# A change to a kernel

A Trainium2 kernel in raw Bass. Each change is traced through the code before it is run; then its result is given, and at the end why.

## The inputs

From the reference program:

~~~python
D_MODEL = 1024
BATCH = 1
SEQ = 512
DEPTH = 1
HEAD_DIM = 64
RWKV_HEADS = D_MODEL // HEAD_DIM
RWKV_WIDTH = RWKV_HEADS * HEAD_DIM
DECAY_LORA = 64
AAA_LORA = 64
GATE_LORA = 160
RWKV_COLS = 3 * RWKV_WIDTH + DECAY_LORA + AAA_LORA + GATE_LORA
GN_EPS = 64e-5
ATTN_PAIRS = ((128, 1), (512, 4), (2048, 16))
ATTN_GROUPS = 3
ATTN_HEADS_PER_GROUP = 4
ATTN_HEADS = ATTN_GROUPS * ATTN_HEADS_PER_GROUP
ATTN_WIDTH = ATTN_HEADS * HEAD_DIM
N_BRANCHES = 2
IN_COLS = RWKV_COLS + 3 * ATTN_WIDTH + N_BRANCHES * D_MODEL
D_FF = 2816
RMS_EPS = 1e-6
NEG_INF = -1e30
DEPTH_2 = 2
CTX_LEN = 256
GRID_W = 64
Q_BLOCK = 128
ROPE_THETA = 10000.0
EPS = 1e-6
MLA_HEADS = 6
MLA_Q_RANK = 256
MLA_KV_RANK = 128
MLA_NOPE = 64
MLA_ROPE = 32
MLA_V = 64
MLA_WIDTH = MLA_HEADS * MLA_V
GQA_HEADS = 6
GQA_KV_HEADS = 2
GQA_HEAD_DIM = 64
GQA_WIDTH = GQA_HEADS * GQA_HEAD_DIM
CONV_CH = 256
CONV_K = 31
MIX_WIDTH = MLA_WIDTH + GQA_WIDTH + CONV_CH
L_MLA_KV = 0
L_MLA_KR = L_MLA_KV + MLA_KV_RANK
def setup_inputs(seed=0):
    out = dict(first_inputs(seed))
    for name, value in second_inputs(seed + 1).items():
        if name != "x":
            out[name + "_2"] = value
    return out
def setup_inputs(seed=0):
    import zlib
    import numpy as np
    out = dict(_drawn_inputs(seed))
    spreads = {}
    factors = {'b_gate': 4.732,
     'rwkv_w2': 8.0,
     'rwkv_a0': 5.392,
     'rwkv_ln_b': 8.0,
     'attn_q_norm': 8.0,
     'attn_k_norm': 8.0,
     'ctx_2': 7.542,
     'c_ctx_2': 2.899,
     'norm_w_2': 8.0,
     'b_mod_2': 6.935,
     'mla_q_norm_2': 8.0,
     'mla_w_uq_2': 3.855,
     'mla_kv_norm_2': 8.0,
     'gqa_q_norm_2': 8.0,
     'gqa_k_norm_2': 8.0,
     'conv_dw_b_2': 8.0,
     'conv_ln_w_2': 8.0,
     'conv_ln_b_2': 8.0,
     'conv_pw_b_2': 8.0}
    for name, (base, spread) in spreads.items():
        noise = np.random.default_rng([zlib.crc32(name.encode()), seed]).standard_normal(out[name].shape)
        drawn = base * np.exp(spread * noise) if base else spread * noise
        out[name] = __import__('jax').numpy.asarray(drawn.astype(out[name].dtype))
    for name, factor in factors.items():
        out[name] = (out[name] * factor).astype(out[name].dtype)
    return out
~~~

## The kernel

This version passes the check below. Parts that the changes do not touch are left out, as marked.

~~~python
from contextlib import ExitStack
import numpy as np
import concourse.bass as bass
from concourse import mybir
F32 = mybir.dt.float32
F32R = mybir.dt.float32r
I32 = mybir.dt.int32
ACT = mybir.ActivationFunctionType
ALU = mybir.AluOpType
AX = mybir.AxisListType.X
P = 128
D = 1024
T = 512
TC = 256
TT = T + TC
KT = D // P
HD = 64
D_FF = 2816
FT = D_FF // P
# ... lines 20 to 27 left out
CHUNK = 64
# ... lines 29 to 33 left out
BLOCKS = T // P
# ... lines 35 to 43 left out
KB = TT // P
# ... lines 45 to 48 left out
FFN_OUT_LOOPS = KT // 2
# ... lines 50 to 60 left out
    out, at = {}, 0
# ... lines 62 to 75 left out
COL = columns()
def rope_tables(dim):
# ... lines 78 to 82 left out
    for d in range(dim):
        pos = (t // GRID_W if d < r else t % GRID_W).astype(np.float32)
        ang = pos * freqs[d % half]
        first = d % r < half
# ... lines 87 to 90 left out
def constant_arrays():
# ... lines 92 to 94 left out
    ones = np.ones((P, P), np.float32)
# ... lines 96 to 98 left out
    before = (s < c).astype(np.float32)
    upto = (s <= c).astype(np.float32)
    after = (s > c).astype(np.float32)
# ... lines 102 to 117 left out
    first = np.concatenate([square[:, 3 * P:], scan, masks], 1)
# ... lines 119 to 132 left out
MERGE_ORDER = (7, 5, 0, 1, 2, 3, 4, 6)
# ... lines 134 to 139 left out
class Steps:
    def __init__(self, counter, names, times=1):
        self.sem, self.base, self.names, self.times, self.next = counter.sem, counter.total, list(names), times, 0
# ... lines 143 to 145 left out
    def at(self, name, i=0):
        return self.sem, self.base + self.index[name] + 1 + i * len(self.names)
    def before(self, name, i):
        assert self.base + self.index[name] + 1 > len(self.names), "a wait below one"
        return self.sem, self.base + self.index[name] + 1 - len(self.names) + i * len(self.names)
    def last(self):
        return self.sem, self.base + len(self.names) * self.times
    def inc(self, name):
        assert self.names[self.next % len(self.names)] == name, (self.names[self.next % len(self.names)], name)
        self.next += 1
        return self.sem, 1
class Stage:
    def __init__(self, k, blocks, pe=(), act=(), dve=(), times=1):
        self.k, self.b0, self.times = k, k.blocks, times
        self.entry = {"pe": (k.pe.sem, k.pe.total), "act": (k.act.sem, k.act.total), "dve": (k.dve.sem, k.dve.total)}
        self.pe, self.act, self.dve = Steps(k.pe, pe, times), Steps(k.act, act, times), Steps(k.dve, dve, times)
        k.blocks += blocks * times
    def enter(self, eng, mine):
        for name, (sem, count) in self.entry.items():
            if count:
                eng.wait_ge(sem, count)
        if mine != "pe" and self.b0:
            eng.wait_ge(self.k.blocks_used, self.b0)
def block_kernel(nc, xT, ctxT, vec, square, first, levels, trig, lora, wstream, outT):
    nblocks = wstream.shape[0]
    with ExitStack() as ctx:
        sem = lambda name: ctx.enter_context(nc.semaphore(name))
        class K:
            pe, act, dve = Counter(sem("tensor_steps")), Counter(sem("scalar_steps")), Counter(sem("vector_steps"))
            blocks_used = sem("blocks_used")
            blocks = 0
# ... lines 177 to 185 left out
        at = [-(-nc.sbuf_base // 64) * 64]
# ... lines 187 to 194 left out
        VEC = fixed("VEC", [P, COL["total"]])
        SQC = fixed("SQC", [P, 3 * P])
# ... lines 197 to 199 left out
        at[0] = max(at[0], shared_at + 4 * SC["total"])
        TRIG = nc.alloc_sbuf_tensor_at("TRIG", [P, SC["total"]], F32, offset=shared_at)
        EPS = fixed("EPS", [P, 2])
# ... lines 203 to 206 left out
        ROOTN = fixed("ROOTN", [P, 2 * KB + 2])
        MX2, NM2, DEN2 = (fixed(n, [P, 4 * KB]) for n in ("MX2", "NM2", "DEN2"))
        at[0] = -(-at[0] // 64) * 64
# ... lines 210 to 223 left out
        bank = [psum[i // 2][:, i % 2, :] for i in range(8)]
        two_banks = [psum[i][:, :, :].rearrange("p a n -> p (a n)") for i in range(4)]
        col = lambda name, i=0, rows=slice(0, P): VEC[rows, bass.ds(COL[name] + i, 1)]
        eye, ones, heads = SQC[:, 0:P], SQC[:, P:2 * P], SQC[:, 2 * P:3 * P]
        def round_block(act, q, i=0, nb=0):
            act.wait_ge(raw_full[q % 2], 16 * (q // 2 + 1) + i * (8 * nb))
            if q >= 2:
                act.wait_ge(k.blocks_used, q - 1 + i * nb)
            act.activation(WHI[:, q % 2, :], RAW[:, q % 2, :], ACT.Copy).then_inc(rounded, 1)
        def tile_of(t, slot, u, m=P):
            return t[:, slot, u * P:u * P + m]
        def product(pe, out, slot, units, hi, lo, last, ready=None):
            mm = None
            for n, (u, kt) in enumerate(units):
                first, end = n == 0, n == len(units) - 1
# ... lines 239 to 247 left out
        def block_out(eng, q, i=0, nb=0):
            eng.wait_ge(k.blocks_used, q + 1 + i * nb)
        class Norm:
            def __init__(self, hf, *groups):
# ... lines 252 to 283 stand in the diff
                src = nm.hf[:, k_ % 4, 0:n]
                if shift:
                    ins = act.activation(hi(t), src, ACT.Identity, bias=shift(t))
                else:
                    ins = act.activation(hi(t), src, ACT.Copy)
                ins.then_inc(*st.act.inc(f"hi{g}_{t}"))
        def norm_vector(dve, nm):
# ... lines 291 to 296 stand in the diff
            def scaled(k_):
                g, t = nm.order[k_]
                x, n, hi, lo, gain, shift = nm.groups[g]
                if k_ >= 4:
                    dve.wait_ge(*st.dve.at("lo%d_%d" % nm.order[k_ - 4]))
# ... lines 302 to 305 left out
            for k_, (g, t) in enumerate(nm.order):
                x, n, hi, lo, gain, shift = nm.groups[g]
                dve.wait_ge(*st.act.at(f"hi{g}_{t}"))
                src, high = nm.hf[:, k_ % 4, 0:n], hi(t).bitcast(F32)
# ... lines 310 to 314 left out
                if k_ + 2 < len(nm.order):
                    scaled(k_ + 2)
        def plain_norm(gain):
            return Norm(HF, (lambda t: X[:, t, :], T, lambda t: HHI[:, t, :], lambda t: HLO[:, t, :], lambda t: col(gain, t), None))
# ... lines 319 to 331 stand in the diff
        HHI, HLO = fa("HHI", [P, KT, T], F32R), fa("HLO", [P, KT, T], F32R)
# ... lines 333 to 349 stand in the diff
                act.wait_ge(*st.dve.at(f"x{t}"))
# ... lines 351 to 364 stand in the diff
                if q % 2 == 0:
                    pe.wait_ge(*st.act.before(f"silu{q // 2}", i))
                else:
                    pe.wait_ge(*st.dve.before(f"lo{q // 2}", i))
                block_ready(pe, st.b0 + q, i, 4)
# ... lines 370 to 386 stand in the diff
            st = f.down
            pe.wait_ge(*f.up.dve.at("lo1", FT // 2 - 2))
            with pe.Fori(0, FFN_OUT_LOOPS) as i:
                q = 0
                for n in range(2):
                    pe.wait_ge(*st.dve.before(f"x{n}", i))
                    for m in range(FFN_OUT_PER_TILE):
                        units = [(u, UNITS * m + u) for u in range(UNITS) if UNITS * m + u < FT]
                        if m == FFN_OUT_PER_TILE - 1:
                            pe.wait_ge(*f.up.dve.last())
                        block_ready(pe, st.b0 + q, i, f.nb)
                        product(pe, bank[4 + n], (st.b0 + q) % 2, units, lambda t: GHI[:, t, :], lambda t: GLO[:, t, :],
                                (m == 0, m == FFN_OUT_PER_TILE - 1)).then_inc(k.blocks_used, 1)
                        q += 1
        def squares(act, st, parts, n, i):
            for c, (x, w) in enumerate(parts):
# ... lines 403 to 428 stand in the diff
            with act.Fori(0, FFN_OUT_LOOPS) as i:
                for q in range(f.nb):
                    round_block(act, st.b0 + q + 2, i, f.nb)
                    if (q + 1) % (f.nb // 2) == 0:
# ... lines 433 to 441 stand in the diff
                    block_out(dve, st.b0 + 2 * n, i, 4)
                    dve.tensor_tensor(gate, gate, FRSTD[:, :], ALU.mult).then_inc(*st.dve.inc(f"gate{n}"))
                    block_out(dve, st.b0 + 2 * n + 1, i, 4)
                    dve.tensor_tensor(up, up, FRSTD[:, :], ALU.mult).then_inc(*st.dve.inc(f"up{n}"))
                    dve.wait_ge(*st.act.at(f"silu{n}", i))
                    dve.wait_ge(*st.dve.at(f"up{n}", i))
                    dve.tensor_tensor(up, up, SILU[:, n, :], ALU.mult).then_inc(*st.dve.inc(f"mul{n}"))
                    dve.wait_ge(*st.act.at(f"hi{n}", i))
                    dve.tensor_tensor(GLO[:, i * 2 + n, :], up, GHI[:, i * 2 + n, :].bitcast(F32), ALU.subtract)\
# ... lines 451 to 466 stand in the diff
        LD = ra("LD", [P, 3, T])
        W3S = ra("W3S", [P, 2, 3 * P])
        KA1 = ra("KA1", [P, KT])
# ... lines 470 to 516 left out
        PER_LAYER = MODS // LAYERS
# ... lines 518 to 555 left out
        def paired_blocks(pe, b0, parts):
            block_ready(pe, b0)
            block_ready(pe, b0 + 1)
            for t in range(KT):
                for g, (norm, hi, lo, outs) in enumerate(parts):
                    pe.wait_ge(*norm.dve.at(f"lo{g}_{t}"))
# ... lines 562 to 610 left out
        def rwkv_tensor(pe, st):
# ... lines 612 to 616 left out
            unit = lambda t: lambda s, n: t[s, n * CHUNK:(n + 1) * CHUNK]
            wide = lambda lo, hi: lambda s, n: (lo if n < HALF else hi)[s, (n % HALF) * 2 * CHUNK:(n % HALF + 1) * 2 * CHUNK]
            mat = lambda t: lambda s, n: t[s, n, 0:CHUNK]
            with pe.Fori(0, PAIRS // 2) as i:
# ... lines 621 to 641 left out
                def streamed(q):
# ... lines 643 to 645 left out
                    slot, last = (st.b0 + b) % 2, KT - 1
# ... lines 647 to 676 left out
                def token_sums(name, p, src, *waits):
                    for w in waits:
                        pe.wait_ge(*w)
                    for b in range(BLOCKS):
                        mm = pe.matmul(SETS[p].B[0][:, 2 * b:2 * b + 2], src[:, b * P:(b + 1) * P], two_heads, start=True, stop=True)
                    mm.then_inc(*S.inc(f"{name}_{p}"))
                def spread(name, p, *waits):
# ... lines 684 to 935 left out
        def rwkv_vector(dve, st):
# ... lines 937 to 943 left out
            with dve.Fori(0, PAIRS // 2) as i:
# ... lines 945 to 1056 left out
                for l in range(LAYERS):
                    ms = slice(l * PER_LAYER, (l + 1) * PER_LAYER)
                    bias = VEC[:, bass.ds(COL[f"b_mod{l}"] + i * PER_LAYER, PER_LAYER)].rearrange("p (n o) -> p n o", o=1).to_broadcast([P, PER_LAYER, 2])
# ... lines 1060 to 1076 left out
        att_at.at = after_yh
        YBHI, YBLO = att_at("YBHI", [P, AT_TILES, T], F32R), att_at("YBLO", [P, AT_TILES, T], F32R)
        after_yb = att_at.at
        att_at.at = after_pairs
        SQA, VCH, RNA = (att_at(n, [P, 2, T]) for n in ("SQA", "VCH", "RNA"))
        att_at.at = after_pairs
# ... lines 1083 to 1090 left out
        att_at.at = pbuf_at
# ... lines 1092 to 1232 left out
        def attention_tensor(pe, st):
# ... lines 1234 to 1253 left out
            for u, (c, g, h) in enumerate(UNITS_AT):
# ... lines 1255 to 1269 left out
                for b, w in keys:
                    first = w == 1 and (width(g) == 1 or b == 0)
# ... lines 1272 to 1332 left out
        def attention_vector(dve, st):
# ... lines 1334 to 1375 left out
            for u, (c, g, h) in enumerate(UNITS_AT):
                sc = two_banks[u % 2]
                dve.wait_ge(*S.at(f"sc{u}"))
                if g == 0:
                    dve.tensor_tensor(sc[:, P:2 * P], sc[:, P:2 * P], mask(1, 1), ALU.add)
                    dve.tensor_tensor(four(sc)[:, 1:, :], four(sc)[:, 1:, :], mask(0, 2).rearrange("p (o n) -> p o n", o=1)
                                      .to_broadcast([P, BLOCKS - 1, 2 * P]), ALU.add).then_inc(*V.inc(f"mk{u}"))
                else:
                    dve.tensor_tensor(four(sc)[:, :, P:], four(sc)[:, :, P:], mask(g, 1).rearrange("p (o n) -> p o n", o=1)
                                      .to_broadcast([P, BLOCKS, P]), ALU.add).then_inc(*V.inc(f"mk{u}"))
                dve.wait_ge(*V.at(f"mk{u}"))
                if g == 0:
                    dve.tensor_reduce(MX[:, u, 0:1], sc[:, P:2 * P], AX, ALU.max)
                    dve.tensor_reduce(MX[:, u, 1:BLOCKS], four(sc)[:, 1:, :], AX, ALU.max).then_inc(*V.inc(f"mx{u}"))
                else:
                    dve.tensor_reduce(MX[:, u, :], four(sc)[:, :, P:], AX, ALU.max).then_inc(*V.inc(f"mx{u}"))
                dve.wait_ge(*V.at(f"mx{u}"))
                dve.tensor_scalar(NM[:, u, :], MX[:, u, :], -HD ** -0.5, None, ALU.mult).then_inc(*V.inc(f"nm{u}"))
# ... lines 1394 to 1419 left out
        def merge_tensor(pe, st):
# ... lines 1421 to 1423 left out
            before = {}
            for b, (q, n) in enumerate(merge_blocks()):
                if q in before:
                    pe.wait_ge(*(att.act.at(before[q]) if q == "ga" and before[q] == f"ga{MERGE_ORDER[0]}" else (A if q[0] == "g" else V).at(before[q])))
# ... lines 1428 to 1433 left out
        def merge_scalar(act, st):
            A, V = st.act, st.dve
            before = {"ga": f"ga{MERGE_ORDER[0]}"}
            for b, (q, n) in enumerate(merge_blocks()):
# ... lines 1438 to 1440 left out
                if b and q[0] == "g":
                    if q in before:
                        act.wait_ge(*V.at("p" + before[q][1:]))
                    before[q] = f"{q}{n}"
                    act.activation((G0 if q == "ga" else G1)[:, :], bank[MERGE_BANK[q]], ACT.Sigmoid,
                                   bias=col("b_gate", n + (KT if q == "gb" else 0))).then_inc(*A.inc(f"{q}{n}"))
                if q == "pb":
                    act.wait_ge(*V.at(f"sum{n}"))
                    act.activation(MHI[:, n, :], MF[:, :], ACT.Copy).then_inc(*A.inc(f"hi{n}"))
            act.wait_ge(*V.last())
# ... lines 1451 to 1453 left out
        def merge_vector(dve, st):
            A, V = st.act, st.dve
            st.enter(dve, "dve")
            for b, (q, n) in enumerate(merge_blocks()):
# ... lines 1458 to 1467 left out
                dve.tensor_tensor(MF[:, :], early_at(n) if n < EARLY else P0[:, :], P1[:, :], ALU.add).then_inc(*V.inc(f"sum{n}"))
                dve.wait_ge(*A.at(f"hi{n}"))
                dve.tensor_tensor(MLO[:, n, :], MF[:, :], MHI[:, n, :].bitcast(F32), ALU.subtract).then_inc(*V.inc(f"lo{n}"))
        def out_tensor(pe, f):
            st = f.pre
            st.enter(pe, "pe")
            for t in range(KT):
                if t >= 2:
                    pe.wait_ge(*st.dve.at(f"x{t - 2}"))
# ... lines 1477 to 1484 stand in the diff
            for t in range(KT):
# ... lines 1486 to 1491 stand in the diff
            for t in range(KT):
# ... lines 1493 to 1498 stand in the diff
                self.width = T if self.last else TT
                self.parts = [(0, T)] if self.last else [(0, T), (T, TC)]
                l0 = l * MOD_TILES
                self.gain = Stage(k, 0, (), (), ("gain",))
                self.norm = Norm(HFB, *[
# ... lines 1504 to 1508 left out
                self.gate = Stage(k, 2, (), ("gate0", "gate1"), (), GATE2_BLOCKS // 2)
                self.taps = Stage(k, 0, (), (), ["first0", "first1"])
                self.tap = Stage(k, 0, (), (), ["tap0", "tap1"], CONV_K - 2)
                self.tap_out = Stage(k, 0, (), (), ["conv0", "conv1"])
                pe, act, dve = self.small_steps()
# ... lines 1514 to 1523 stand in the diff
                return sum(n for _, n, _ in self.parts_of(t))
            NORMED = (("mq", (0, 1)), ("mkv", (2,)), ("gk", (4,)), ("gq0", (6,)), ("gq1", (7,)), ("gq2", (8,)))
            def win_plan(self):
                return {2: ["sum mq"], 3: ["sum mkv"], 5: ["sum gk"], 6: ["gv tokens", "swap gk"], 7: ["sum gq0"],
                        8: ["swap gq0", "sum gq1"], 9: ["swap gq1", "sum gq2"], 11: ["swap gq2"]}
# ... lines 1529 to 1565 left out
            def heads_steps(self):
# ... lines 1567 to 1569 left out
                def scored(j):
                    parts = ("l", "h") if us[2 * j][3] < BLOCKS else ("h",)
# ... lines 1572 to 1575 left out
                for j in range(n):
                    low = us[2 * j][3] < BLOCKS
                    parts = ("l", "h") if low else ("h",)
                    both = (2 * j, 2 * j + 1)
# ... lines 1580 to 1602 left out
        CQHI, CQLO = sa("CQHI", [P, 2, TT], F32R), sa("CQLO", [P, 2, TT], F32R)
# ... lines 1604 to 1634 left out
        SQ_SLOT = {0: 0, 1: 1, 2: 0, 4: 1, 6: 0, 7: 1, 8: 0}
# ... lines 1636 to 1677 left out
        def win_scalar(act, L):
# ... lines 1679 to 1681 left out
            for t, tile in enumerate(WIN2):
# ... lines 1683 to 1694 left out
                if t in SQ_SLOT:
                    before = [u for u in range(t) if SQ_SLOT.get(u) == SQ_SLOT[t]]
# ... lines 1697 to 1727 left out
        def win_vector(dve, L):
# ... lines 1729 to 1736 left out
            for t, tile in enumerate(WIN2):
                for s in L.win_plan().get(t, ()):
# ... lines 1739 to 1747 left out
                    if kind == "sum":
# ... lines 1749 to 1756 left out
                        if name in ("mq", "mkv"):
                            src, hi, lo = ((RW[:, 0:2, 0:w], CQHI[:, :, 0:w], CQLO[:, :, 0:w]) if name == "mq" else
# ... lines 1759 to 1830 left out
        def small_tensor(pe, L):
# ... lines 1832 to 1847 left out
            parts = [(at, w) for at, w in L.parts]
# ... lines 1849 to 1900 left out
        def small_scalar(act, L):
# ... lines 1902 to 1916 left out
            for i in range(2):
                for at, n, place_at in cp:
                    ins = act.activation(RW[:, i, at:at + n], CACC[:, i, place_at:place_at + n], ACT.Silu,
                                         scale=col(f"cln_w{l}", i), bias=col(f"cln_b{l}", i))
# ... lines 1921 to 1983 left out
        COLS = 2 * KB
# ... lines 1985 to 2047 left out
        def heads_scalar(act, L):
# ... lines 2049 to 2053 left out
            def exponent(u):
                kind, _, a, qb = us[u]
                act.wait_ge(*V.at(f"nm{u}"))
# ... lines 2057 to 2067 left out
            for j in range(n):
                for a in range(2):
                    exponent(2 * j + a)
                if us[2 * j][3] < BLOCKS:
                    for a in range(2):
# ... lines 2073 to 2075 left out
                        act.activation(PTS[:, a, 0:T], TURNED[a][:, 0:T], ACT.Copy).then_inc(*A.inc(f"pt{2 * j + a}"))
# ... lines 2077 to 2079 left out
        def heads_vector(dve, L):
# ... lines 2081 to 2085 left out
            def largest(u):
                kind, i, a, qb = us[u]
                lo, hi = part_cols(u)
                nm = NM2[:, u % COLS:u % COLS + 1]
                for z, c, cols in (("l", slice(0, T), lo), ("h", slice(T, TT), hi)):
                    if z == "h" or qb < BLOCKS:
                        dve.wait_ge(*S.at(f"sc{z}{u}"))
                        dve.tensor_reduce(MX2[:, cols], SCORES[a][:, c], AX, ALU.max).then_inc(*V.inc(f"mx{z}{u}"))
                dve.wait_ge(*V.at(f"mxh{u}"))
                if qb < BLOCKS:
                    dve.tensor_scalar(nm, MX2[:, lo], MX2[:, hi], -scale_of(kind), ALU.max, ALU.mult).then_inc(*V.inc(f"nm{u}"))
                else:
                    dve.tensor_scalar(nm, MX2[:, hi], -scale_of(kind), None, ALU.mult).then_inc(*V.inc(f"nm{u}"))
            def inverse(j):
                c, h = 2 * j % COLS, COLS + 2 * j % COLS
                dve.wait_ge(*A.at(f"exh{2 * j + 1}"))
                if us[2 * j][3] < BLOCKS:
                    dve.tensor_tensor(DEN2[:, c:c + 2], DEN2[:, c:c + 2], DEN2[:, h:h + 2], ALU.add).then_inc(*V.inc(f"dn{j}"))
                    dve.wait_ge(*V.at(f"dn{j}"))
                    h = c
                dve.reciprocal(DEN2[:, c:c + 2], DEN2[:, h:h + 2]).then_inc(*V.inc(f"ri{j}"))
# ... lines 2107 to 2120 left out
            def rest(j):
# ... lines 2122 to 2133 left out
            rest(n - 2)
            result(n - 1)
            rest(n - 1)
            R = L.rest
# ... lines 2138 to 2143 stand in the diff
            pe.wait_ge(*L.heads.dve.last())
            def rest_ready(u):
                if u >= 6:
                    pe.wait_ge(*L.rest.dve.at(f"lo{u}"))
            with pe.Fori(0, KT // 2) as i:
                for n in range(2):
                    pe.wait_ge(*st.dve.before(f"x{n}" if L.last else f"c{n}", i))
# ... lines 2151 to 2155 left out
        def out2_scalar(act, L):
            st = L.out
            full = KT // 2 - (1 if L.last else 0)
            with act.Fori(0, full) as i:
                for n in range(2):
                    round_block(act, st.b0 + n + 2, i, 2)
                    squares(act, st, L.sources, n, i)
            if L.last:
                round_block(act, st.b0 + KT)
                for n in range(2):
                    squares(act, st, L.sources, n, full)
# ... lines 2167 to 2197 stand in the diff
            for t in range(KT):
                dve.scalar_tensor_tensor(out=OUT[:, t, :], in0=X[:, t, :], scalar=col("final_norm", t), in1=bank[7],
                                         op0=ALU.mult, op1=ALU.mult).then_inc(*st.dve.inc(f"out{t}"))
        cond = Stage(k, 0, (), ("silu", "hi"), ("lo",))
        ffn1 = FFN("ffn1_norm", False)
        mix = plain_norm("mix_norm")
        lora_st = Stage(k, PRO_BLOCKS, (), [f"pb{c}" for c in range(LORA_BLOCKS + 1)] + ["tanh", "sig"] + [f"pb{c}" for c in range(LORA_BLOCKS + 1, PRO_BLOCKS)],
                        ("zero", "ka1", "d0", "o0", "d1", "o1", "d2", "o2"))
        pairs_st = Stage(k, LOOP_BLOCKS, rw_pe, rw_act, rw_dve, PAIRS // 2)
        att_in = Stage(k, ATT_BLOCKS, ain_pe, ain_act, ain_dve)
        att = Stage(k, 2 * EARLY, att_pe, att_act, att_dve)
        merge = Stage(k, len(merge_blocks()), (), merge_act, merge_dve)
        ffn2 = FFN("ffn2_norm", True)
# ... lines 2211 to 2217 stand in the diff
        def _(sp):
            sp.dma_start(VEC[:, :], vec).then_inc(vec_in, 16)
            sp.dma_start(X[:, 0, :], xT[:, 0, :]).then_inc(x_in[0], 16)
# ... lines 2221 to 2227 left out
            sp.dma_start(FCC[:, :], first).then_inc(first_in, 16)
# ... lines 2229 to 2233 left out
            for z in range(4):
                sp.wait_ge(*final.dve.at(f"out{2 * z + 1}"))
# ... lines 2236 to 2238 left out
        def _(pool):
            pool.memset(EPS[:, 0:1], RMS_EPS).then_inc(filled, 1)
            pool.memset(EPS[:, 1:2], GN_EPS).then_inc(filled, 1)
# ... lines 2242 to 2248 left out
                        .then_inc(split, 1)
        @block.tensor
        def _(pe):
# ... lines 2252 to 2258 stand in the diff
            attention_tensor(pe, att)
            merge_tensor(pe, merge)
# ... lines 2261 to 2268 stand in the diff
                heads_tensor(pe, L)
                out2_tensor(pe, L)
            final_tensor(pe, final)
        @block.scalar
        def _(act):
# ... lines 2274 to 2276 left out
            act.activation(CS[:, :, :], c2, ACT.Silu).then_inc(*cond.act.inc("silu"))
            act.wait_ge(*cond.act.at("silu"))
            act.activation(CHL[:, :, 0:2], CS[:, :, :], ACT.Copy).then_inc(*cond.act.inc("hi"))
            round_block(act, 0)
            for t in range(KT):
# ... lines 2282 to 2287 stand in the diff
            rwkv_scalar(act, pairs_st)
            attention_in_scalar(act, att_in)
            attention_scalar(act, att)
            merge_scalar(act, merge)
            out_scalar(act, ffn2)
# ... lines 2293 to 2301 left out
            final_scalar(act, final)
        @block.vector
        def _(dve):
            dve.wait_ge(vec_in, 16)
            dve.wait_ge(*cond.act.at("hi"))
# ... lines 2307 to 2312 stand in the diff
            norm_vector(dve, mix)
            lora_vector(dve, lora_st)
            rwkv_vector(dve, pairs_st)
# ... lines 2316 to 2354 left out
def stream(a):
    def ffn(n):
        w = a[f"ffn{n}_w_in"][0]
        gate, up, down = blocks_of(w[:, :D_FF]), blocks_of(w[:, D_FF:]), blocks_of(a[f"ffn{n}_w_out"][0])
# ... lines 2359 to 2370 left out
    for n in range(PAIRS // 2):
        kinds = {"M": iter([t for m in mods for t in m[n * per:(n + 1) * per]]), "S": iter(two[n + 1])}
# ... lines 2373 to 2394 left out
def second_layer(a, l):
    w = a["w_in_2"][l]
    cut = np.cumsum([0, MLA_Q_RANK, MLA_KV_RANK, MLA_ROPE, GQA_KV * HD, GQA_KV * HD, GQA_HEADS * HD, 2 * CONV_CH, D])
    mq, mkv, kr, gk, gv, gq, conv, gate = (w[:, cut[i]:cut[i + 1]] for i in range(8))
# ... lines 2399 to 2403 left out
    gate = np.concatenate([gate[:, :g0], heads_in_order(gate[:, g0:g1], 1), gate[:, g1:]], 1)
# ... lines 2405 to 2464 left out
def layout(a):
    square, first, levels, second = constant_arrays()
# ... lines 2467 to 2476 left out
    ins = [nc.dram_tensor(f"in_{name}", v.shape, mybir.dt.from_np(v.dtype), kind="ExternalInput").ap() for name, v in arrays.items()]
# ... lines 2478 to 2481 left out
~~~

## The check

Each version is built for the chip and then run in the instruction-level simulator with its race detector on. The run must end, and the outputs must be finite and agree with the reference within bounds. A version can fail by a data race, a semaphore race, a deadlock, NaN or inf, wrong values, a read of memory that it has not written, or a refusal by the build. The simulator fills memory that was never written with NaN and refuses most reads of bytes that still belong to an earlier tile.

## Change 1, to the kernel above

~~~diff
--- before.py
+++ after.py
@@ -252,32 +252,47 @@
                 self.hf, self.groups = hf, groups
                 self.blocks = [(g, b) for g, grp in enumerate(groups) for b in range(grp[1] // P)]
                 self.order = [(g, t) for t in range(KT) for g in range(len(groups))]
-                dve = ["rstd"] + [f"h{g}_{t}" for g, t in self.order[:2]]
+                dve = ["first", "both", "rstd"] + [f"h{g}_{t}" for g, t in self.order[:2]]
                 for k_, (g, t) in enumerate(self.order):
                     dve += [f"lo{g}_{t}"] + [f"h{g2}_{t2}" for g2, t2 in self.order[k_ + 2:k_ + 3]]
                 self.st = Stage(k, 0, ("sum", "spread"), ["table", "std"] + [f"hi{g}_{t}" for g, t in self.order], dve)
-        def token_sums(pe, blocks, out):
+        def token_sums(pe, blocks, out, src):
             for m, (g, b) in enumerate(blocks):
-                mm = pe.matmul(out[:, 2 * m:2 * m + 2], SQSUM[g][:, b * P:(b + 1) * P], ones[:, 0:2], start=True, stop=True)
+                mm = pe.matmul(out[:, 2 * m:2 * m + 2], src[g][:, b * P:(b + 1) * P], ones[:, 0:2], start=True, stop=True)
             return mm
+        def late_sums(pe, st, blocks, out, before):
+            parts = [g for g, b in blocks if b == 0]
+            i = before.dve.times - 1
+            for g in parts:
+                pe.wait_ge(*before.dve.at(f"{'ab'[g]}1", i))
+            token_sums(pe, blocks, out, SQSUM)
+            for g in parts:
+                pe.wait_ge(*before.act.at(f"{'sc'[g]}q1", i))
+            token_sums(pe, blocks, out[:, 2 * KB:], [t[:, 1, :] for t in SQT]).then_inc(*st.pe.inc("sum"))
+        def both_sums(dve, st, w, out):
+            dve.wait_ge(*st.pe.at("sum"))
+            dve.tensor_copy(ROOTN[:, 0:w], out[:, 0:w]).then_inc(*st.dve.inc("first"))
+            dve.wait_ge(*st.dve.at("first"))
+            dve.tensor_tensor(ROOTN[:, 0:w], ROOTN[:, 0:w], out[:, 2 * KB:2 * KB + w], ALU.add).then_inc(*st.dve.inc("both"))
         def spread_roots(pe, blocks):
             for m, (g, b) in enumerate(blocks):
                 mm = pe.matmul(bank[7 - g][:, b * P:(b + 1) * P], ROOTN[:, 2 * m:2 * m + 1].to_broadcast([P, P]), eye, start=True, stop=True)
             return mm
         def token_roots(act, blocks, sums):
+            sums = ROOTN if sums is None else sums
             return act.activation(ROOTN[:, 0:2 * len(blocks)], sums[:, 0:2 * len(blocks)], ACT.Sqrt, scale=1.0 / D, bias=EPS[:, 0:1])
-        def norm_tensor(pe, nm):
+        def norm_tensor(pe, nm, before):
             st = nm.st
+            late_sums(pe, st, nm.blocks, bank[3], before)
             st.enter(pe, "pe")
-            token_sums(pe, nm.blocks, bank[5]).then_inc(*st.pe.inc("sum"))
             pe.wait_ge(*st.dve.at("rstd"))
             spread_roots(pe, nm.blocks).then_inc(*st.pe.inc("spread"))
         def norm_scalar(act, nm):
             st = nm.st
             act.activation(ROOTN[:, 2 * KB:], EPS[:, 0:2], ACT.Sqrt).then_inc(*st.act.inc("table"))
             st.enter(act, "act")
-            act.wait_ge(*st.pe.at("sum"))
-            token_roots(act, nm.blocks, bank[5]).then_inc(*st.act.inc("std"))
+            act.wait_ge(*st.dve.at("both"))
+            token_roots(act, nm.blocks, None).then_inc(*st.act.inc("std"))
             for k_, (g, t) in enumerate(nm.order):
                 x, n, hi, lo, gain, shift = nm.groups[g]
                 act.wait_ge(*st.dve.at(f"h{g}_{t}"))
@@ -291,6 +306,7 @@
             st = nm.st
             st.enter(dve, "dve")
             w = 2 * len(nm.blocks)
+            both_sums(dve, st, w, bank[3])
             dve.wait_ge(*st.act.at("std"))
             dve.reciprocal(ROOTN[:, 0:w], ROOTN[:, 0:w]).then_inc(*st.dve.inc("rstd"))
             dve.wait_ge(*st.pe.at("spread"))
@@ -319,13 +335,14 @@
         class FFN:
             def __init__(self, norm_col, updates):
                 self.gain, self.updates = norm_col, updates
-                self.pre = Stage(k, KT if updates else 0, [f"sum{t}" for t in range(KT)], [f"{n}{t}" for t in range(KT) for n in ("hi", "sq")] + ["std"],
-                                 [f"{n}{t}" for t in range(KT) for n in (["x"] if updates else []) + ["lo"]] + ["rstd"])
+                names = lambda *kinds: [f"{n}{t}" for t in range(KT) for n in kinds]
+                self.pre = Stage(k, KT if updates else 0, ("sum", "spread"), (names("hi", "sq") if updates else names("hi") + names("sq")) + ["table", "std", "rstd"],
+                                 (names("x", "lo", "add") if updates else names("lo") + names("add")) + ["root"])
                 self.up = Stage(k, 4, (), ("silu0", "hi0", "silu1", "hi1"), ("gate0", "up0", "mul0", "lo0", "gate1", "up1", "mul1", "lo1"), FT // 2)
                 self.nb = 2 * FFN_OUT_PER_TILE
                 self.parts = [(X, T)] + ([(XC, TC)] if updates else [])
                 self.down = Stage(k, self.nb, (), [f"{n}{z}" for z in range(2) for n in ("sq", "cq")[:len(self.parts)]],
-                                  [f"{n}{z}" for z in range(2) for n in ("x", "a", "b")[:1 + len(self.parts)]], FFN_OUT_LOOPS)
+                                  [f"{n}{z}" for z in range(2) for n in ("a", "b")[:len(self.parts)] + ("x",)], FFN_OUT_LOOPS)
         xc_at = (arena - 4 * KT * TC) // 64 * 64
         XC = place("XC", [P, KT, TC], xc_at)
         fa = Area(0)
@@ -333,17 +350,13 @@
         after_h = fa.at
         GHI, GLO = fa("GHI", [P, FT, T], F32R), fa("GLO", [P, FT, T], F32R)
         SILU = fa("SILU", [P, 2, T])
-        FSTD, FRSTD = fa("FSTD", [P, T]), fa("FRSTD", [P, T])
+        SUMF, FRSTD = fa("SUMF", [P, T]), fa("FRSTD", [P, T])
         upper = fa.at
         SQT = [fa("SQX", [P, 2, T]), fa("SQCTX", [P, 2, TC])]
         SQSUM = [fa("SUMX", [P, T]), fa("SUMCTX", [P, TC])]
         assert fa.at <= xc_at
         na = Area(after_h)
         SQ4, HF = na("SQ4", [P, 4, T]), na("HF", [P, 4, T])
-        def square_sum(pe, f, t):
-            st = f.pre
-            pe.wait_ge(*st.act.at(f"sq{t}"))
-            pe.matmul(bank[7], ones, SQ4[:, t % 4, :], start=t == 0, stop=t == KT - 1).then_inc(*st.pe.inc(f"sum{t}"))
         def gained_scalar(act, f, t):
             st = f.pre
             if f.updates:
@@ -351,14 +364,25 @@
             else:
                 act.wait_ge(x_in[t], 16)
             act.activation(HHI[:, t, :], X[:, t, :], ACT.Copy, scale=col(f.gain, t)).then_inc(*st.act.inc(f"hi{t}"))
+        def squared_scalar(act, f, t):
+            st = f.pre
             if t >= 4:
-                act.wait_ge(*st.pe.at(f"sum{t - 4}"))
+                act.wait_ge(*st.dve.at(f"add{t - 4}"))
             act.activation(SQ4[:, t % 4, :], X[:, t, :], ACT.Square).then_inc(*st.act.inc(f"sq{t}"))
         def gained_vector(dve, f, t):
             st = f.pre
             dve.wait_ge(*st.act.at(f"hi{t}"))
             dve.scalar_tensor_tensor(out=HLO[:, t, :], in0=X[:, t, :], scalar=col(f.gain, t), in1=HHI[:, t, :].bitcast(F32), op0=ALU.mult,
                                      op1=ALU.subtract).then_inc(*st.dve.inc(f"lo{t}"))
+        def added_vector(dve, f, t):
+            st = f.pre
+            dve.wait_ge(*st.act.at(f"sq{t}"))
+            if t:
+                dve.wait_ge(*st.dve.at(f"add{t - 1}"))
+                dve.tensor_tensor(SUMF[:, :], SUMF[:, :], SQ4[:, t % 4, :], ALU.add).then_inc(*st.dve.inc(f"add{t}"))
+            else:
+                dve.tensor_copy(SUMF[:, :], SQ4[:, 0, :]).then_inc(*st.dve.inc("add0"))
+        TOKENS = [(0, b) for b in range(BLOCKS)]
         def ffn_tensor(pe, f):
             st, pre = f.up, f.pre
             def up(q, i, ready=None):
@@ -370,17 +394,20 @@
                 product(pe, bank[q], (st.b0 + q) % 2, [(u, u) for u in range(KT)], lambda t: HHI[:, t, :],
                         lambda t: HLO[:, t, :], WHOLE, ready).then_inc(k.blocks_used, 1)
             def first_ready(t):
-                if t and not f.updates:
-                    square_sum(pe, f, t - 1)
                 pe.wait_ge(*pre.dve.at(f"lo{t}"))
             block_ready(pe, st.b0)
             product(pe, bank[0], st.b0 % 2, [(u, u) for u in range(KT)], lambda t: HHI[:, t, :],
                     lambda t: HLO[:, t, :], WHOLE, first_ready).then_inc(k.blocks_used, 1)
-            square_sum(pe, f, KT - 1)
             for q in range(1, 4):
                 block_ready(pe, st.b0 + q)
                 product(pe, bank[q], (st.b0 + q) % 2, [(u, u) for u in range(KT)], lambda t: HHI[:, t, :],
                         lambda t: HLO[:, t, :], WHOLE).then_inc(k.blocks_used, 1)
+                if q == 1:
+                    pe.wait_ge(*pre.dve.at(f"add{KT - 1}"))
+                    token_sums(pe, TOKENS, bank[6], [SUMF]).then_inc(*pre.pe.inc("sum"))
+                if q == 2:
+                    pe.wait_ge(*pre.dve.at("root"))
+                    spread_roots(pe, TOKENS).then_inc(*pre.pe.inc("spread"))
             with pe.Fori(1, FT // 2) as i:
                 for q in range(4):
                     up(q, i)
@@ -403,26 +430,47 @@
                 if not (c and x is XC and "c0" not in st.dve.index):
                     act.wait_ge(*st.dve.at(f"{'xc'[c]}{n}", i))
                 a = "ab"[c]
-                act.wait_ge(*st.dve.before(f"{a}{n}", i))
+                act.wait_ge(*(st.dve.at(f"{a}0", i) if n else st.dve.before(f"{a}1", i)))
                 act.activation(SQT[c][:, n, :], x[:, i * 2 + n, :], ACT.Square).then_inc(*st.act.inc(f"{'sc'[c]}q{n}"))
+        def no_squares(dve, n):
+            for c in range(n):
+                dve.memset(SQSUM[c][:, :], 0.0)
+                ins = dve.memset(SQT[c][:, 1, :], 0.0)
+            return ins
         def sum_squares(dve, st, parts, n, i):
             for c in range(len(parts)):
-                dve.wait_ge(*st.act.at(f"{'sc'[c]}q{n}", i))
-                dve.tensor_tensor(SQSUM[c][:, :], SQSUM[c][:, :], SQT[c][:, n, :], ALU.add).then_inc(*st.dve.inc(f"{'ab'[c]}{n}"))
+                if n:
+                    dve.wait_ge(*st.act.at(f"{'sc'[c]}q0", i))
+                else:
+                    dve.wait_ge(*st.act.before(f"{'sc'[c]}q1", i))
+                dve.wait_ge(*(st.dve.at(f"{'ab'[c]}0", i) if n else st.dve.before(f"{'ab'[c]}1", i)))
+                dve.tensor_tensor(SQSUM[c][:, :], SQSUM[c][:, :], SQT[c][:, 1 - n, :], ALU.add).then_inc(*st.dve.inc(f"{'ab'[c]}{n}"))
         def ffn_scalar(act, f):
             st, pre = f.up, f.pre
-            act.wait_ge(*pre.pe.at(f"sum{KT - 1}"))
-            act.activation(FSTD[:, :], bank[7], ACT.Sqrt, scale=1.0 / D, bias=EPS[:, 0:1]).then_inc(*pre.act.inc("std"))
-            with act.Fori(0, FT // 2) as i:
-                for n in range(2):
+            def unit(n, i, head=()):
+                if not head:
                     block_out(act, st.b0 + 2 * n, i, 4)
                     round_block(act, st.b0 + 2 * n + 2, i, 4)
+                act.wait_ge(*st.dve.at(f"gate{n}", i))
+                act.activation(SILU[:, n, :], bank[2 * n], ACT.Silu).then_inc(*st.act.inc(f"silu{n}"))
+                if not head:
+                    round_block(act, st.b0 + 2 * n + 3, i, 4)
+                act.wait_ge(*st.dve.at(f"mul{n}", i))
+                act.activation(GHI[:, i * 2 + n, :], bank[2 * n + 1], ACT.Copy).then_inc(*st.act.inc(f"hi{n}"))
+            block_out(act, st.b0)
+            round_block(act, st.b0 + 2)
+            act.activation(ROOTN[:, 2 * KB:], EPS[:, 0:2], ACT.Sqrt).then_inc(*pre.act.inc("table"))
+            act.wait_ge(*pre.pe.at("sum"))
+            token_roots(act, TOKENS, bank[6]).then_inc(*pre.act.inc("std"))
+            round_block(act, st.b0 + 3)
+            act.wait_ge(*pre.pe.at("spread"))
+            act.activation(FRSTD[:, :], bank[7], ACT.Copy).then_inc(*pre.act.inc("rstd"))
+            unit(0, 0, head=True)
+            unit(1, 0)
+            with act.Fori(1, FT // 2) as i:
+                for n in range(2):
                     act.wait_ge(*st.dve.before(f"mul{n}", i))
-                    act.wait_ge(*st.dve.at(f"gate{n}", i))
-                    act.activation(SILU[:, n, :], bank[2 * n], ACT.Silu).then_inc(*st.act.inc(f"silu{n}"))
-                    round_block(act, st.b0 + 2 * n + 3, i, 4)
-                    act.wait_ge(*st.dve.at(f"mul{n}", i))
-                    act.activation(GHI[:, i * 2 + n, :], bank[2 * n + 1], ACT.Copy).then_inc(*st.act.inc(f"hi{n}"))
+                    unit(n, i)
             st = f.down
             if f.updates:
                 act.wait_ge(ctx_in, 16)
@@ -433,9 +481,11 @@
                         squares(act, st, f.parts, q // (f.nb // 2), i)
         def ffn_vector(dve, f):
             st, pre = f.up, f.pre
+            w = 2 * BLOCKS
+            no_squares(dve, len(f.parts))
             dve.wait_ge(*pre.act.at("std"))
-            dve.reciprocal(FRSTD[:, :], FSTD[:, :]).then_inc(*pre.dve.inc("rstd"))
-            dve.wait_ge(*pre.dve.at("rstd"))
+            dve.reciprocal(ROOTN[:, 0:w], ROOTN[:, 0:w]).then_inc(*pre.dve.inc("root"))
+            dve.wait_ge(*pre.act.at("rstd"))
             with dve.Fori(0, FT // 2) as i:
                 for n in range(2):
                     gate, up = bank[2 * n], bank[2 * n + 1]
@@ -451,16 +501,14 @@
                        .then_inc(*st.dve.inc(f"lo{n}"))
             st = f.down
             st.enter(dve, "dve")
-            for c in range(len(f.parts)):
-                dve.memset(SQSUM[c][:, :], 0.0)
             with dve.Fori(0, FFN_OUT_LOOPS) as i:
                 for n in range(2):
                     per = f.nb // 2
+                    sum_squares(dve, st, f.parts, n, i)
                     block_out(dve, st.b0 + per * (n + 1) - 1, i, f.nb)
                     xt = X[:, i * 2 + n, :]
                     dve.scalar_tensor_tensor(out=xt, in0=bank[4 + n], scalar=0.5, in1=xt, op0=ALU.mult, op1=ALU.add)\
                        .then_inc(*st.dve.inc(f"x{n}"))
-                    sum_squares(dve, st, f.parts, n, i)
         ra = Area(after_h)
         YA = ra("YA", [P, KT, T])
         after_ya = ra.at
@@ -1477,8 +1525,6 @@
                 block_ready(pe, st.b0 + t)
                 product(pe, bank[4 + t % 2], (st.b0 + t) % 2, ALLK, lambda t: MHI[:, t, :], lambda t: MLO[:, t, :], WHOLE)\
                     .then_inc(k.blocks_used, 1)
-                if t:
-                    square_sum(pe, f, t - 1)
         def out_scalar(act, f):
             st = f.pre
             st.enter(act, "act")
@@ -1486,6 +1532,7 @@
                 block_out(act, st.b0 + t)
                 round_block(act, st.b0 + t + 2)
                 gained_scalar(act, f, t)
+                squared_scalar(act, f, t)
         def out_vector(dve, f):
             st = f.pre
             st.enter(dve, "dve")
@@ -1493,6 +1540,7 @@
                 block_out(dve, st.b0 + t)
                 dve.tensor_tensor(X[:, t, :], bank[4 + t % 2], X[:, t, :], ALU.add).then_inc(*st.dve.inc(f"x{t}"))
                 gained_vector(dve, f, t)
+                added_vector(dve, f, t)
         class Layer:
             def __init__(self, l):
                 self.l, self.last = l, l == LAYERS - 1
@@ -1514,10 +1562,10 @@
                 self.small = Stage(k, SMALL2_BLOCKS, pe, act, dve)
                 pe, act, dve = self.heads_steps()
                 self.heads = Stage(k, 0, pe, act, dve)
-                self.rest = Stage(k, 0, (), (), ["lo6", "lo7"])
+                self.rest = Stage(k, 0, (), (), ["lo6", "lo7", "zero"])
                 self.sources = [(X, T)] if self.last else [(X, T), (XC, TC)]
                 self.out = Stage(k, 2, (), [f"{n}{z}" for z in range(2) for n in ("sq", "cq")[:len(self.parts)]],
-                                 [f"{n}{z}" for z in range(2) for n in ("x", "c")[:len(self.parts)] + ("a", "b")[:len(self.parts)]], KT // 2)
+                                 [f"{n}{z}" for z in range(2) for n in ("a", "b")[:len(self.parts)] + ("x", "c")[:len(self.parts)]], KT // 2)
             def parts_of(self, t):
                 return [(0, T, t % 2)] + ([(T, TC, 2 + t % 2)] if not self.last or WIN2[t] in ("mkv", "kr", "gk", "gv") else [])
             def tokens(self, t):
@@ -2138,6 +2186,8 @@
             for n in range(6, Y_TILES):
                 dve.tensor_tensor(YLO[:, n, 0:L.width], YC[:, n - 6, 0:L.width], YHI[:, n, 0:L.width].bitcast(F32), ALU.subtract)\
                    .then_inc(*R.dve.inc(f"lo{n}"))
+            R.enter(dve, "dve")
+            no_squares(dve, len(L.sources)).then_inc(*R.dve.inc("zero"))
         def out2_tensor(pe, L):
             st = L.out
             pe.wait_ge(*L.heads.act.last())
@@ -2167,31 +2217,30 @@
         def out2_vector(dve, L):
             st = L.out
             st.enter(dve, "dve")
-            for c in range(len(L.sources)):
-                dve.memset(SQSUM[c][:, :], 0.0)
             with dve.Fori(0, KT // 2) as i:
                 for n in range(2):
+                    sum_squares(dve, st, L.sources, n, i)
                     block_out(dve, st.b0 + n, i, 2)
                     for c, (at, w) in enumerate(L.parts):
                         x = (XC if c else X)[:, i * 2 + n, :]
                         dve.scalar_tensor_tensor(out=x, in0=bank[4 + n + 2 * c][:, 0:w],
                                                  scalar=MOD[:, i * 2 + (L.l * MOD_TILES + 2 * KT + n), c:c + 1], in1=x,
                                                  op0=ALU.mult, op1=ALU.add).then_inc(*st.dve.inc(f"{'xc'[c]}{n}"))
-                    sum_squares(dve, st, L.sources, n, i)
         OUT = place("OUT", [P, KT, T], 0)
         FINAL = [(0, b) for b in range(BLOCKS)]
         def final_tensor(pe, st):
+            late_sums(pe, st, FINAL, bank[0], layers[-1].out)
             st.enter(pe, "pe")
-            token_sums(pe, FINAL, bank[0]).then_inc(*st.pe.inc("sum"))
             pe.wait_ge(*st.dve.at("rstd"))
             spread_roots(pe, FINAL).then_inc(*st.pe.inc("spread"))
         def final_scalar(act, st):
             act.activation(ROOTN[:, 2 * KB:], EPS[:, 0:2], ACT.Sqrt).then_inc(*st.act.inc("table"))
             st.enter(act, "act")
-            act.wait_ge(*st.pe.at("sum"))
-            token_roots(act, FINAL, bank[0]).then_inc(*st.act.inc("std"))
+            act.wait_ge(*st.dve.at("both"))
+            token_roots(act, FINAL, None).then_inc(*st.act.inc("std"))
         def final_vector(dve, st):
             st.enter(dve, "dve")
+            both_sums(dve, st, 2 * BLOCKS, bank[0])
             dve.wait_ge(*st.act.at("std"))
             dve.reciprocal(ROOTN[:, 0:2 * BLOCKS], ROOTN[:, 0:2 * BLOCKS]).then_inc(*st.dve.inc("rstd"))
             dve.wait_ge(*st.pe.at("spread"))
@@ -2211,7 +2260,7 @@
         layers = []
         for l in range(LAYERS):
             layers.append(Layer(l))
-        final = Stage(k, 0, ("sum", "spread"), ("table", "std"), ["rstd"] + [f"out{t}" for t in range(KT)])
+        final = Stage(k, 0, ("sum", "spread"), ("table", "std"), ["first", "both", "rstd"] + [f"out{t}" for t in range(KT)])
         k.planned = k.blocks
         block = ctx.enter_context(nc.Block())
         @block.sync
@@ -2252,7 +2301,7 @@
             pe.wait_ge(const_in, 16)
             ffn_tensor(pe, ffn1)
             pe.wait_ge(first_in, 16)
-            norm_tensor(pe, mix)
+            norm_tensor(pe, mix, ffn1.down)
             lora_tensor(pe, lora_st)
             rwkv_tensor(pe, pairs_st)
             attention_in_tensor(pe, att_in)
@@ -2261,8 +2310,8 @@
             out_tensor(pe, ffn2)
             ffn_tensor(pe, ffn2)
             pe.wait_ge(trig_in, 16)
-            for L in layers:
-                norm_tensor(pe, L.norm)
+            for n, L in enumerate(layers):
+                norm_tensor(pe, L.norm, layers[n - 1].out if n else ffn2.down)
                 win_tensor(pe, L)
                 gate_tensor(pe, L)
                 small_tensor(pe, L)
@@ -2282,6 +2331,8 @@
                 gained_scalar(act, ffn1, t)
                 if t == KT // 2:
                     round_block(act, 1)
+            for t in range(KT):
+                squared_scalar(act, ffn1, t)
             ffn_scalar(act, ffn1)
             norm_scalar(act, mix)
             lora_scalar(act, lora_st)
@@ -2307,6 +2358,8 @@
             dve.tensor_tensor(CHL[:, :, 2:4], CS[:, :, :], CHL[:, :, 0:2].bitcast(F32), ALU.subtract).then_inc(*cond.dve.inc("lo"))
             for t in range(KT):
                 gained_vector(dve, ffn1, t)
+            for t in range(KT):
+                added_vector(dve, ffn1, t)
             ffn_vector(dve, ffn1)
             dve.wait_ge(first_in, 16)
             dve.wait_ge(levels_in, 16)
~~~

### Trace

1. Hunks in order.
- Norm: DVE steps gain `first`, `both`. `late_sums` makes two matmul sets into one bank (columns 0.. and 2*KB..), and `both_sums` adds them into ROOTN. Norm sums move from bank 5 to bank 3.
- FFN: `pre` gets new step lists, and `down` puts a/b before x. FSTD becomes SUMF. `square_sum` on PE is replaced by `squared_scalar` plus `added_vector`.
- `ffn_tensor`: token sums go to bank 6 after q=1, and the spread to bank 7 after q=2.
- `squares`/`sum_squares`: the add lags by one half trip. `no_squares` zeroes SQSUM and SQT slot 1.
- `ffn_scalar`: first trip peeled. `ffn_vector`: root taken in ROOTN.
- out/out2: `rest` gains `zero`, the sums move ahead of x, and final uses bank 0.
- Call sites pass the preceding stage.

2. Step lists against emission. ffn1 ACT emits hi0..hi7, sq0..sq7, then `table`, `std`, `rstd`; this is `names("hi") + names("sq")` plus three. ffn2 emits hi, sq per tile from `out_scalar`. DVE ffn1 emits lo0..7, add0..7, `root`; ffn2 emits x, lo, add per tile, then `root`. Down DVE emits a0 [b0] x0 a1 [b1] x1, and out2 emits a0 b0 x0 c0 a1 b1 x1 c1, both as listed. The assertion in `inc` holds.

3. Does the peeled head of the FFN lock up? ACT: `block_out(act, st.b0)` needs product 0, which needs the lo steps, given by DVE before any add. ACT rounds b0+2, which needs `blocks_used` >= b0+1, already met. It then waits for `sum`. PE runs q=1 on block b0+1, rounded earlier, then waits `add7`. add7 needs sq7, which ACT issued before `ffn_scalar`; sq4 waits add0, and DVE issues add0 once lo7 is out. PE posts `sum`, ACT posts `std`, and DVE posts `root`. PE meanwhile runs q=2 on b0+2, then waits `root` and posts `spread`. ACT rounds b0+3 needing `blocks_used` >= b0+2, met by q=1, before it waits `spread`. PE q=3 follows. No cycle.

4. Round sequence. ACT rounds b0+2, b0+3 in the head, b0+4, b0+5 in `unit(1, 0)`, then from i=1 the loop gives 4i+2..4i+5. Blocks stay in order with none repeated. The wait on `before(mul)` now precedes `block_out`, but mul of trip i-1 was already awaited by `unit`. The count comes out right.

5. Are banks 6 and 7 free? In ffn2 the out products use banks 4 and 5, and `out_tensor` begins with `st.enter(pe, "pe")`, so the merge readers are done. ACT reads bank 6 after `sum` and bank 7 after `spread`, while PE writes banks 2 and 3. The accesses are ordered by those waits.

6. Lagged sums, trip by trip. Trip 0, n=0: DVE adds SQT slot 1 (zeros) into SQSUM (zeros). Its `before` waits are at or below the bases, so the memset must be ordered otherwise: `st.enter(dve, "dve")` waits for DVE's entry total, incremented by instructions behind the memset; in out2 that total includes `zero`. n=1: DVE waits sq0 of trip 0 and a0, then adds slot 0. Trip 2, n=0 waits sq1 of trip 1 and adds slot 1. Last trip (3): a1 adds slot 0, leaving slot 1 of trip 3 outside SQSUM. `late_sums` supplies it with `[t[:, 1, :] for t in SQT]`, so all eight tiles count once.

7. Does ACT overwrite a slot still being read? For n=1 it waits `at("a0", i)`, the reader of slot 1 from trip i-1 (or of the zeros). For n=0 it waits `before("a1", i)`, the reader of slot 0 from trip i-1. Both slots are covered. Cycle check: a0 at trip i needs sq1 of i-1, needing x1 of i-1, which DVE issued earlier. PE's `before(x)` points to a finished trip. It progresses.

8. `late_sums` before `st.enter`. Bank 3 after an FFN: its last readers are hi1 and lo1, and lo1 waits hi1; the down loop on PE waits `f.up.dve.last()`. After a layer, out2 uses banks 4..7, and PE began it by waiting `heads.act.last()` and `heads.dve.last()`. Bank 0 for final is closed by the same waits. Two sets in one bank: each matmul has start and stop true and accumulates nothing. The Trainium skill's PSUM page says such a start clears written bits across the bank but leaves the data, so columns 0..11 survive the second set at 12..23.

9. Groups. ffn1.down has only a/sq and mix has one group. ffn2.down and layer 0's out have both parts, covering two-group norms. The last out has one part, and FINAL has one group. The names exist where they are looked up.

10. ROOTN is 14 columns wide: sums use 0..11 and `table` 12..13. DVE writes `first`, waits for it, writes `both`; ACT roots in place after `both`; DVE inverts after `std`; PE reads after `rstd` or `root`. Each `tensor_tensor` has one PSUM input, which is legal. The FFN's `root` needs `std`, and its spread precedes the mix norm's `both_sums`, whose `enter` waits the PE total.

11. Can SQSUM and SQT be overwritten under PE's late reads? DVE waits `sum` before the norm continues, and ACT waits `both`. Closed on those lines.

12. New write times in memory. In bytes per partition: HHI/HLO 0..32 KiB, GHI/GLO to 120, SILU to 124, SUMF 124..126, FRSTD to 128 KiB. SUMF replaces FSTD in size, so space is unchanged. In ffn1 add0 copies before any read. In ffn2, however, SUMF is now written during `out_vector`, while PE still reads MHI/MLO; FSTD was written only after those products. Where MHI/MLO lie is in lines left out, so an overlap cannot be shown or excluded.

13. The memsets. In ffn2 they follow `out_vector`, whose last `block_out` means all out products are finished. In the layer, `R.enter` waits for the heads on all engines; YHI/YLO reads by PE in out2 already coexisted with SQSUM and SQT writes. `R.enter` does not wait for lo6/lo7, which read YC; YC's place is also left out. No printed line shows an overlap.

14. Weighing. Steps 2 to 11 close by printed waits: no cycle, no lost tile in the sum, no unordered bank. The riskiest new access is SUMF written by `add0..7` during ffn2's out stage; `st.enter(dve, "dve")` closes it against merge work, and only the unseen position of MHI/MLO remains. If something fails, it should be an overlap of that kind, a race or damaged values. The forecast is a pass.

Verdict before the run: it passes the check (chance of passing: 73 in 100).

### Result

The version passed the check.

## Why change 1 passed

A near version failed with a data race:

~~~text
RaceCondition: Single-core race (core 0)
READ(SUMF_73) without proper synchronization with prior op WRITE(SUMF_73) which is DVE instruction #10, but this READ is only synchronized with DVE instructions through #0.
Prior Instruction I-12272 : DVE TensorCopy wait:S[scalar_steps]>=11 out=[dt.float32@SUMF_73_set:[[512, 128], [1, 512]]] in=[dt.float32@SQ4_79_set:[[2048, 128], [1, 512]]]  update:S[vector_steps]++1
Current Instruction I-12274 : DVE TensorTensor wait:S[scalar_steps]>=12 out=[dt.float32@SUMF_73_set:[[512, 128], [1, 512]]] in=[dt.float32@SUMF_73_set:[[512, 128], [1, 512]], dt.float32@SQ4_79_set+512:[[2048, 128], [1, 512]]] op=AluOpType.add  update:S[vector_steps]++1
~~~

From that version to this one (the hunks that bear on the fault; 13 others are left out):

~~~diff
--- before.py
+++ after.py
@@ -372,4 +379,5 @@
             dve.wait_ge(*st.act.at(f"sq{t}"))
             if t:
+                dve.wait_ge(*st.dve.at(f"add{t - 1}"))
                 dve.tensor_tensor(SUMF[:, :], SUMF[:, :], SQ4[:, t % 4, :], ALU.add).then_inc(*st.dve.inc(f"add{t}"))
             else:
@@ -431,4 +444,5 @@
                 else:
                     dve.wait_ge(*st.act.before(f"{'sc'[c]}q1", i))
+                dve.wait_ge(*(st.dve.at(f"{'ab'[c]}0", i) if n else st.dve.before(f"{'ab'[c]}1", i)))
                 dve.tensor_tensor(SQSUM[c][:, :], SQSUM[c][:, :], SQT[c][:, 1 - n, :], ALU.add).then_inc(*st.dve.inc(f"{'ab'[c]}{n}"))
         def ffn_scalar(act, f):
~~~

The easiest place to break is the running sum in `added_vector`. In ffn1 each add after `add0` reads and rewrites `SUMF` just after the preceding DVE instruction wrote it. The line that keeps it right is `dve.wait_ge(*st.dve.at(f"add{t - 1}"))`, a DVE wait on its own step count.

The near version lacked that line and waited only for the ACT square. Its message names the pair: prior I-12272, a DVE TensorCopy with `scalar_steps]>=11`, and I-12274, a DVE TensorTensor with `scalar_steps]>=12`, both on `SUMF_73`. In ffn1 the cond stage gives two ACT steps and hi0..hi7 eight, so sq0 is step 11 and sq1 step 12. On DVE, cond gives one step and lo0..lo7 eight, so add0 is #10, as reported. The pair is therefore add0 and add1, and the read was synchronized only "through #0".

The rule comes from the message: program order on DVE does not order a read after a write. The Trainium skill's VectorE page agrees that the DRAIN does not make a same-engine read-after-write safe. Its measured cases are not this full-tile pattern, so whether the near version would give wrong sums on a chip is not run.

The accumulation in `SQSUM` gained the same kind of wait in `sum_squares`: `a0` for n=1, the previous trip's `a1` for n=0. The near run stopped before it reached that accumulation.

The trace in hindsight. The forecast was right, but the deciding line was not named: no step mentions that `added_vector` waits for `add{t - 1}`. Step 14 did pick `SUMF` as the riskiest access, but for an overlap with MHI/MLO and not for its own read-after-write. The nearest reasoning is step 6, which closes `SQSUM` with "waits sq0 of trip 0 and a0", and step 10 with the wait for `first`. One step is too broad. Step 3 says that the lo steps are "given by DVE before any add" and that add0 comes once lo7 is out; that holds for ffn1 only. In ffn2 `out_vector` issues x, lo and add tile by tile, as step 2 says, so add0 comes before lo1. Step 3's conclusion that there is no cycle still stands.

Steps 12 and 13 rested on left-out placements of MHI/MLO and YC; the pass settles for the simulator that no overlap was caught there. Step 9 relied in part on the left-out group list of the layer norms.

To carry over. When a sum moves from PSUM accumulation to repeated VectorE adds in one buffer, check that each add is ordered after the add before it by a wait or an explicit drain; the wait for its new operand does this only where it also shows that the add before is complete, which in ffn1 it did not.
